# First phase of the input projection reworked: two gate blocks with the rope key columns computed directly, two gate blocks moved to the seven-product scheme, input loads spread over two DMA queues

A Trainium2 kernel in Tile, reviewed for correctness before it was run.

## The reference

~~~python
import jax, jax.numpy as jnp
from jax import lax
import numpy as np
D_MODEL = 1024
BATCH = 1
SEQ = 1024
DEPTH = 1
MLA_HEADS = 4
QK_NOPE_DIM = 128
QK_ROPE_DIM = 64
QK_DIM = QK_NOPE_DIM + QK_ROPE_DIM
V_HEAD_DIM = 128
Q_LORA_RANK = 512
KV_LORA_RANK = 256
MLA_WIDTH = MLA_HEADS * V_HEAD_DIM
ROPE_THETA = 10000.0
Q_BLOCK = 128
POOL_WINDOWS = (2, 4, 8, 16)
POOL_GROUPS = len(POOL_WINDOWS)
POOL_WIDTH = D_MODEL - MLA_WIDTH
POOL_GROUP_DIM = POOL_WIDTH // POOL_GROUPS
MIX_WIDTH = MLA_WIDTH + POOL_WIDTH
IN_SPLITS = (Q_LORA_RANK, KV_LORA_RANK, QK_ROPE_DIM, MLA_WIDTH, POOL_WIDTH, POOL_WIDTH)
IN_WIDTH = sum(IN_SPLITS)
RMS_EPS = 1e-6
LN_EPS = 1e-5
kernel_name = "hybrid_mla_multiscale_pool_deepnorm"
def rms_norm(x, g):
    xf = x.astype(jnp.float32)
    inv = lax.rsqrt(jnp.mean(xf * xf, axis=-1, keepdims=True) + RMS_EPS)
    return (xf * inv).astype(x.dtype) * g
def layer_norm(x, g, b):
    xf = x.astype(jnp.float32)
    mu = jnp.mean(xf, axis=-1, keepdims=True)
    var = jnp.mean(jnp.square(xf - mu), axis=-1, keepdims=True)
    return ((xf - mu) * lax.rsqrt(var + LN_EPS)).astype(x.dtype) * g + b
def rope_cos_sin(positions, dtype):
    half = QK_ROPE_DIM // 2
    inv_freq = ROPE_THETA ** (-jnp.arange(half, dtype=jnp.float32) / half)
    ang = positions.astype(jnp.float32)[..., None] * inv_freq
    return jnp.cos(ang).astype(dtype), jnp.sin(ang).astype(dtype)
def apply_rope(t, cos, sin):
    t1, t2 = jnp.split(t, 2, axis=-1)
    return jnp.concatenate([t1 * cos - t2 * sin, t1 * sin + t2 * cos], axis=-1)
def mla_branch(x_q, x_kv, k_rope_raw, positions, q_norm_g, w_uq, kv_norm_g, w_ukv):
    B, S, _ = x_q.shape
    cos, sin = rope_cos_sin(positions, x_q.dtype)
    q = (rms_norm(x_q, q_norm_g) @ w_uq).reshape(B, S, MLA_HEADS, QK_DIM)
    q_nope, q_rope = q[..., :QK_NOPE_DIM], q[..., QK_NOPE_DIM:]
    q_rope = apply_rope(q_rope, cos[:, :, None, :], sin[:, :, None, :])
    kv = (rms_norm(x_kv, kv_norm_g) @ w_ukv).reshape(B, S, MLA_HEADS, QK_NOPE_DIM + V_HEAD_DIM)
    k_nope, v = kv[..., :QK_NOPE_DIM], kv[..., QK_NOPE_DIM:]
    k_rope = apply_rope(k_rope_raw, cos, sin)
    scale = QK_DIM ** -0.5
    nb = S // Q_BLOCK
    qn_b = q_nope.reshape(B, nb, Q_BLOCK, MLA_HEADS, QK_NOPE_DIM).transpose(1, 0, 2, 3, 4)
    qr_b = q_rope.reshape(B, nb, Q_BLOCK, MLA_HEADS, QK_ROPE_DIM).transpose(1, 0, 2, 3, 4)
    pos_b = positions.reshape(B, nb, Q_BLOCK).transpose(1, 0, 2)
    neg = jnp.finfo(jnp.float32).min
    def attend(args):
        qn, qr, pq = args
        s = (jnp.einsum('bqhd,bkhd->bhqk', qn, k_nope)
             + jnp.einsum('bqhr,bkr->bhqk', qr, k_rope)).astype(jnp.float32) * scale
        mask = pq[:, None, :, None] >= positions[:, None, None, :]
        p = jax.nn.softmax(jnp.where(mask, s, neg), axis=-1)
        return jnp.einsum('bhqk,bkhd->bqhd', p.astype(v.dtype), v)
    o = lax.map(attend, (qn_b, qr_b, pos_b))
    return o.transpose(1, 0, 2, 3, 4).reshape(B, S, MLA_WIDTH)
def pool_branch(u, pool_w, pool_scale):
    B, S, _ = u.shape
    uf = u.astype(jnp.float32).reshape(B, S, POOL_GROUPS, POOL_GROUP_DIM)
    cs = jnp.concatenate([jnp.zeros((B, 1, POOL_GROUPS, POOL_GROUP_DIM), jnp.float32),
                          jnp.cumsum(uf, axis=1)], axis=1)
    hi = jnp.arange(S) + 1
    means = []
    for g, w in enumerate(POOL_WINDOWS):
        lo = jnp.maximum(hi - w, 0)
        cnt = (hi - lo).astype(jnp.float32)[None, :, None]
        means.append((cs[:, hi, g] - cs[:, lo, g]) / cnt)
    pooled = jnp.stack(means, axis=2) - uf
    mixed = jnp.einsum('bsgc,gcd->bsgd', pooled.astype(u.dtype), pool_w)
    return mixed.reshape(B, S, POOL_WIDTH) * pool_scale
def setup_inputs(seed: int = 0) -> dict:
    key = jax.random.key(seed)
    ks = jax.random.split(key, 12)
    beta = (8.0 * DEPTH) ** -0.25
    nrm = jax.random.normal
    return {
        "x": nrm(ks[0], (BATCH, SEQ, D_MODEL), jnp.float32),
        "positions": jnp.broadcast_to(jnp.arange(SEQ, dtype=jnp.int32), (BATCH, SEQ)),
        "w_in": nrm(ks[1], (D_MODEL, IN_WIDTH), jnp.float32) * D_MODEL ** -0.5,
        "q_norm_g": 1.0 + 0.05 * nrm(ks[2], (Q_LORA_RANK,), jnp.float32),
        "w_uq": nrm(ks[3], (Q_LORA_RANK, MLA_HEADS * QK_DIM), jnp.float32) * Q_LORA_RANK ** -0.5,
        "kv_norm_g": 1.0 + 0.05 * nrm(ks[4], (KV_LORA_RANK,), jnp.float32),
        "w_ukv": nrm(ks[5], (KV_LORA_RANK, MLA_HEADS * (QK_NOPE_DIM + V_HEAD_DIM)), jnp.float32) * KV_LORA_RANK ** -0.5,
        "pool_w": nrm(ks[6], (POOL_GROUPS, POOL_GROUP_DIM, POOL_GROUP_DIM), jnp.float32) * POOL_GROUP_DIM ** -0.5,
        "pool_scale": 1.0 + 0.1 * nrm(ks[7], (POOL_WIDTH,), jnp.float32),
        "w_out": nrm(ks[8], (MIX_WIDTH, D_MODEL), jnp.float32) * (MIX_WIDTH ** -0.5) * beta,
        "ln_g": 1.0 + 0.05 * nrm(ks[9], (DEPTH, D_MODEL), jnp.float32),
        "ln_b": 0.02 * nrm(ks[10], (DEPTH, D_MODEL), jnp.float32),
    }
def reference(x, positions, w_in, q_norm_g, w_uq, kv_norm_g, w_ukv, pool_w, pool_scale, w_out, ln_g, ln_b):
    alpha = (2.0 * DEPTH) ** 0.25
    splits = [int(c) for c in np.cumsum(IN_SPLITS)[:-1]]
    for layer in range(DEPTH):
        h = x @ w_in
        x_q, x_kv, k_rope_raw, gate_a, u_pool, gate_b = jnp.split(h, splits, axis=-1)
        y_a = mla_branch(x_q, x_kv, k_rope_raw, positions, q_norm_g, w_uq, kv_norm_g, w_ukv) * jax.nn.silu(gate_a)
        y_b = pool_branch(u_pool, pool_w, pool_scale) * jax.nn.silu(gate_b)
        mix = jnp.concatenate([y_a, y_b], axis=-1) @ w_out
        x = layer_norm(alpha * x + mix, ln_g[layer], ln_b[layer])
    return x
_drawn_inputs = setup_inputs
def setup_inputs(seed=0):
    import zlib
    import numpy as np
    out = dict(_drawn_inputs(seed))
    spreads = {}
    factors = {'q_norm_g': 8.0, 'kv_norm_g': 8.0, 'pool_scale': 3.105, 'ln_b': 2.924}
    for name, (base, spread) in spreads.items():
        noise = np.random.default_rng([zlib.crc32(name.encode()), seed]).standard_normal(out[name].shape)
        drawn = base * np.exp(spread * noise) if base else spread * noise
        out[name] = __import__('jax').numpy.asarray(drawn.astype(out[name].dtype))
    for name, factor in factors.items():
        out[name] = (out[name] * factor).astype(out[name].dtype)
    return out
~~~

## The kernel before

This version passed the check below.

Parts that the change does not touch are left out, as marked.

~~~python
import heapq
from contextlib import ExitStack
from fractions import Fraction
import concourse.bass as bass
import concourse.tile as tile
from concourse import mybir
BF16 = mybir.dt.bfloat16
F32 = mybir.dt.float32
F32R = mybir.dt.float32r
I32 = mybir.dt.int32
AF = mybir.ActivationFunctionType
ALU = mybir.AluOpType
AX = mybir.AxisListType
P = 128
S = 1024
KD = 8
NH = 4
NB = S // P
SCALE = 192.0 ** -0.5
ALPHA = 2.0 ** 0.25
RMS_EPS = 1e-6
LN_EPS = 1e-5
NEG = -(2.0 ** 120)
PI = 3.14159265358979
WINDOWS = (2, 4, 8, 16)
N_BIG = 41
N_F32 = 13
LOADED = 18700.0
SCRATCH = 1024
UNIT_ORDER = (2, 3, 4, 0, 6, 5, 1, 7)
SIDE_AT = (9, 12, 16, 28, 20, 22, 29)
TAIL = (0, 320, 512, 768, 1024)
LAG = 3
PS_KINDS = {
    "a2": (0, (0, 1)), "a1": (0, (2, 3, 4, 5)),
    "x2": (1, (1,)), "x1": (1, (2, 3, 4, 5, 0)),
    "p2": (2, (0, 1)), "p1": (2, (2, 3, 4, 5)),
}
C_ID, C_ONE, C_INV, C_CNT, C_HALF, C_END = 0, 128, 256, 257, 272, 280
C_MASK, C_ALL = 280, 408
def two_pi_parts():
    digits = "3.14159265358979323846264338327950288419716939937510582097494459230781640628620899"
    pi = Fraction(digits.replace(".", "")) / 10 ** (len(digits) - 2)
    rest, parts = 1 / (2 * pi), []
    for _ in range(5):
        e = 0
        while rest * Fraction(2) ** e < 2 ** 11:
            e += 1
        part = Fraction(int(rest * Fraction(2) ** e)) / Fraction(2) ** e
        parts.append(float(part))
        rest -= part
    return parts
INV_2PI = two_pi_parts()
class Op:
# ... lines 55 to 62 left out
class Planner:
    ENGINES = ("tensor", "vector", "scalar", "gpsimd", "sync")
    LAT = {
# ... lines 66 to 68 left out
    def __init__(self, nc, tc, plan):
        self.tc, self.plan = tc, plan
        self.ops, self.access, self.pool_of, self.pools, self.avail = [], {}, {}, {}, {}
        self.preset, self.tracked, self.static = {}, set(), None
        for e in self.ENGINES:
            setattr(self, e, Issue(self, e, getattr(nc, e)))
    def tile(self, pool, kind, count, shape, dt):
        names = self.pools.setdefault(kind, (count, []))[1]
        k = len(names)
        if self.plan is None:
            tag = f"plan{shape[1]}" if kind in PS_KINDS else kind
            t = pool.tile(shape, dt, tag=tag, bufs=1, name=f"{kind}_{k}")
        elif kind in PS_KINDS:
            b = PS_KINDS[kind][1][self.plan["slot"][kind, k]]
            t = pool.tile([P, 2, 512] if b < 2 else [P, 512], dt, tag=f"place{b}", bufs=1, name=f"{kind}_{k}")
            if b < 2 and len(shape) == 2:
                t = t[:, 0, :]
        elif kind == "f":
            t = self.static[self.plan["slot"][kind, k]]
        else:
            t = pool.tile(shape, dt, tag=f"{kind}_{self.plan['slot'][kind, k]}", bufs=1, name=f"{kind}_{k}")
# ... lines 90 to 170 left out
    def schedule(self, t0):
# ... lines 172 to 192 left out
        free = dict.fromkeys(self.ENGINES, t0)
        waiting = {e: [o for o in ops if o.eng == e and not o.open] for e in self.ENGINES}
        dma_free, table = LOADED, None
        def fresh(o):
# ... lines 197 to 221 left out
        for _ in ops:
# ... lines 223 to 255 left out
            for q in follow[o.i]:
# ... lines 257 to 262 left out
                if not q.open:
                    waiting[q.eng].append(q)
        return {
            "end": max(o.end for o in ops),
            "start": [o.start for o in ops],
            "slot": {(k, j): slot[x] for k, (_, names) in self.pools.items() for j, x in enumerate(names) if x in slot},
        }
    def issue(self):
        last = {}
        for _, o in sorted(zip(self.plan["start"], self.ops), key=lambda x: (x[0], x[1].i)):
            fn, args, kw = o.call
            ins = fn(*args, **kw).ins
            if o.eng in last:
                self.tc.add_manual_dep(
                    ins, last[o.eng],
                    mybir.DependencyInfo(mybir.DependencyClass.NoSync, mybir.DependencyReason.DATA),
                    reason="planned order",
                )
            last[o.eng] = ins.name
class Acc:
    def __init__(self, tiles):
        self.tiles = tiles
        if len(tiles) == 1:
            self.parts = [(tiles[0].rearrange("p a b -> p (a b)"), slice(0, 1024))]
        else:
            self.parts = [(tiles[0], slice(0, 512)), (tiles[1], slice(512, 1024))]
        self.banks = [(self.bank(n), slice(n * 512, n * 512 + 512)) for n in range(2)]
    def bank(self, n):
        return self.tiles[0][:, n, :] if len(self.tiles) == 1 else self.tiles[n]
class Layer:
    def __init__(self, ctx, tc, d, out, plans):
        self.tc, self.nc, self.d, self.out, self.plans = tc, tc.nc, d, out, plans
        c = ctx.enter_context(tc.tile_pool(name="const", bufs=1))
        man = ctx.enter_context(tc.tile_pool(name="man", bufs=1))
        self.cst = c.tile([P, C_END], F32, name="cst")
        self.prm = c.tile([P, 10], F32, name="prm")
        self.pp = c.tile([93, 2, 11], I32, name="pp")
        self.cmp = c.tile([93, 11], F32, name="cmp")
        self.viol = c.tile([93, 1], F32, name="viol")
        self.flag = c.tile([1, 1], I32, name="flag")
        self.warm = c.tile([P, 256], BF16, name="warm")
        self.one = c.tile([93, 1], F32, name="one")
        self.maskf = c.tile([P, 128], F32, name="maskf")
        self.small = c.tile([P, 96], F32, name="small")
        self.stats = c.tile([P, 36], F32, name="stats")
        self.ones_r = c.tile([P, 128], F32R, name="ones_r")
        self.r_parts = c.tile([P, 8], F32R, name="r_parts")
        self.lohi = c.tile([P, 2, 8], F32, name="lohi")
        self.m = [man.tile([P, S], F32, name=f"m{i}") for i in range(N_F32)]
        dram = ctx.enter_context(tc.tile_pool(name="spill", bufs=1, space=bass.MemoryType.DRAM))
        self.silu_d = [dram.tile([P, S], F32, name=f"silu_d{i}") for i in range(4)]
        self.yb_d = [dram.tile([P, S], F32, name=f"yb_d{i}") for i in range(4)]
        cst = self.cst
        self.ident = cst[:, C_ID : C_ID + 128]
        self.ones = cst[:, C_ONE : C_ONE + 128]
        self.inv = cst[:, C_INV : C_INV + 1]
        self.cnt = cst[:, C_CNT : C_CNT + 15]
        self.half = cst[:, C_HALF : C_HALF + 8]
    def start(self):
        nc, d, m = self.nc, self.d, self.m
        nc.sync.dma_start(self.pp, d["pos_pair"].rearrange("a p t -> p a t"))
        for k in range(KD):
            nc.sync.dma_start(m[8 + k // 2][:, (k % 2) * 512 : (k % 2) * 512 + 512], d["w_ga"][k])
            for c in [slice(0, 512), slice(512, 1024)] if k == 0 else [slice(0, 1024)]:
                nc.sync.dma_start(m[k][:, c], d["xt"][k][:, c])
        nc.sync.dma_start(self.cst, d["consts"][:, :C_END])
        nc.sync.dma_start(self.prm, d["params"])
        nc.sync.dma_start(self.maskf, d["consts"][:, C_END:C_ALL])
        nc.vector.memset(self.warm, 0.0)
        nc.vector.memset(self.one, 1.0)
        nc.vector.tensor_tensor(out=self.cmp, in0=self.pp[:, 0, :], in1=self.pp[:, 1, :], op=ALU.is_ge)
        nc.vector.tensor_reduce(out=self.viol, in_=self.cmp, axis=AX.X, op=ALU.add)
        with self.tc.tile_pool(name="psf", bufs=1, space=bass.MemoryType.PSUM) as pf:
            wu = pf.tile([P, 256], F32, name="warmup")
            for _ in range(8):
                nc.tensor.matmul(wu, self.warm[:, 0:128], self.warm, start=True, stop=True)
            ps = pf.tile([1, 1], F32, name="psflag")
            nc.tensor.matmul(ps, self.viol, self.one, start=True, stop=True)
            nc.vector.tensor_copy(self.flag, ps)
        return nc.values_load(self.flag[0:1, 0:1], min_val=0, max_val=1023)
    def sub(self, o, a, b):
        self.E.vector.tensor_tensor(out=o, in0=a, in1=b, op=ALU.subtract)
    def mul(self, o, a, b):
        self.E.vector.tensor_tensor(out=o, in0=a, in1=b, op=ALU.mult)
    def add(self, o, a, b):
        self.E.vector.tensor_tensor(out=o, in0=a, in1=b, op=ALU.add)
    def low(self, lo, src, hi, pool=False):
        eng = self.E.gpsimd if pool else self.E.vector
        eng.tensor_tensor(out=lo, in0=src, in1=hi.bitcast(F32), op=ALU.subtract)
    def split(self, h, l, src, pool=False):
        self.E.scalar.copy(h, src)
        self.low(l, src, h, pool)
    def split_acc(self, h, l, acc):
        for f, c in acc.parts:
            self.E.scalar.copy(h[:, c], f)
            self.low(l[:, c], f, h[:, c])
    def T(self, dt=F32R):
        return self.E.tile(self.big, "b", N_BIG, [P, S], dt)
    def F(self):
        return self.E.tile(None if self.plans else self.big, "f", N_F32, [P, S], F32)
    def acc(self):
        if self.stage == 1:
            return Acc([self.E.tile(self.ps, "x2", 1, [P, 2, 512], F32)])
        self.n_acc += 1
        if self.n_acc % 2:
            return Acc([self.E.tile(self.ps, "ap"[self.stage // 2] + "2", 2, [P, 2, 512], F32)])
        return Acc([self.bank(), self.bank()])
    def bank(self):
        kind = ("a1", "x1", "p1")[self.stage]
        return self.E.tile(self.ps, kind, len(PS_KINDS[kind][1]), [P, 512], F32)
    def mm(self, acc, w, x, nk, wk):
        for k in range(nk):
            for s, (a, b) in enumerate(((w[0], x[0][k]), (w[0], x[1][k]), (w[1], x[0][k]))):
                for n in range(2):
                    self.E.tensor.matmul(
                        acc.bank(n), a[:, wk(k)], b[:, n * 512 : n * 512 + 512],
                        start=(k == 0 and s == 0), stop=(k == nk - 1 and s == 2),
                    )
    def run(self, ctx, full):
        tc = self.tc
        tag = "full" if full else "fast"
        self.E = Planner(self.nc, tc, self.plans and self.plans[full])
        self.big = ctx.enter_context(tc.tile_pool(name=f"big_{tag}", bufs=1))
        self.ps = ctx.enter_context(tc.tile_pool(name=f"ps_{tag}", bufs=1, space=bass.MemoryType.PSUM))
        self.n_acc = self.stage = 0
        self.full = full
        E, m = self.E, self.m
        if self.plans:
            E.static = m
        E.tracked = {t.tensor.name for t in self.silu_d + self.yb_d}
        for i in range(12):
            E.preset[m[i].tensor.name] = ("f", i)
            E.pool_of[m[i].tensor.name] = "f"
        for k in range(KD):
            E.avail[m[k].tensor.name] = [(0, 512, 5100.0 + 1960.0 * k), (512, 1024, 5700.0 + 1960.0 * k)]
            if k:
                E.avail[m[k].tensor.name] = [(0, 1024, 7000.0 + 1960.0 * k)]
            E.avail.setdefault(m[8 + k // 2].tensor.name, []).append(
                ((k % 2) * 512, (k % 2) * 512 + 512, 4250.0 if k == 0 else 5750.0 + 1960.0 * k)
            )
        for t in (self.cst, self.prm):
            E.avail[t.tensor.name] = [(0, 1 << 20, 23500.0)]
        self.in_projection()
        self.up_projections()
        self.attention()
        self.out_projection()
        if self.plans is None:
            self.plan = self.E.schedule(4100.0)
        else:
            self.E.issue()
    PAIRS = (("u0", "g0"), ("u1", "g1"), ("u2", "g2"), ("u3", "g3"), ("q0", "q1"), ("q2", "q3"), ("kv0", "kv1"))
    W_IN = [n for p in PAIRS for n in p]
    def load(self, src):
        t = self.F()[:, : src.shape[1]]
        self.E.sync.dma_start(t, src)
        return t
    def load_split(self, src):
        raw, t = self.load(src), (self.T(), self.T())
        self.split(*t, raw)
        return t
    def load_pair(self, i):
        if i < len(self.PAIRS):
            self.raw[i] = [self.load(self.d["w_in"][self.W_IN.index(n)]) for n in self.PAIRS[i]]
    def prepare(self, i):
        if i >= len(self.PAIRS):
            return
        ra, rb = self.raw.pop(i)
        lo, hi = slice(0, 512), slice(512, 1024)
        h1, l1 = self.T(), self.T()
        self.split(h1, l1, ra)
        s12, s34 = self.F(), self.F()
        self.add(s12[:, lo], rb[:, lo], rb[:, hi])
        self.sub(s12[:, hi], s12[:, lo], ra[:, lo])
        self.sub(s34[:, lo], ra[:, lo], rb[:, lo])
        self.sub(s34[:, hi], ra[:, hi], s12[:, hi])
        h2, l2 = self.T(), self.T()
        self.split(h2, l2, s12)
        t = self.T()
        self.split(t[:, lo], t[:, hi], rb[:, hi])
        h3, l3 = self.T(), self.T()
        self.split(h3, l3, s34)
        self.left[i] = {
            "a11": (h1[:, lo], l1[:, lo]), "a12": (h1[:, hi], l1[:, hi]), "a22": (t[:, lo], t[:, hi]),
            "s1": (h2[:, lo], l2[:, lo]), "s2": (h2[:, hi], l2[:, hi]),
            "s3": (h3[:, lo], l3[:, lo]), "s4": (h3[:, hi], l3[:, hi]),
        }
    def multiply(self, i):
        E, left, right = self.E, self.left.pop(i), self.right
        def product(bank, a, b, first=True):
            for k in range(4):
                for s, (p, q) in enumerate(((0, 0), (0, 1), (1, 0))):
                    E.tensor.matmul(
                        bank, left[a][p][:, k * 128 : k * 128 + 128], right[b][k][q],
                        start=(first and k == 0 and s == 0), stop=(k == 3 and s == 2), skip_group_check=not first,
                    )
        c1, c2, t1, t2 = (self.F() for _ in range(4))
        lo, hi = slice(0, 512), slice(512, 1024)
        x, v = self.bank(), self.bank()
        product(x, "a11", "b11")
        E.scalar.copy(t1[:, lo], x)
        product(v, "a12", "b21")
        self.add(c1[:, lo], v, t1[:, lo])
        product(x, "s2", "t2", False)
        E.scalar.copy(t1[:, hi], x)
        y = self.bank()
        product(y, "s1", "t1")
        E.scalar.copy(t2[:, lo], y)
        product(x, "s3", "t3", False)
        E.scalar.copy(t2[:, hi], x)
        self.add(c2[:, hi], t2[:, hi], t2[:, lo])
        v = self.bank()
        product(v, "a22", "t4")
        self.sub(c2[:, lo], t2[:, hi], v)
        product(y, "s4", "b22", False)
        self.add(c1[:, hi], y, t1[:, hi])
        return c1, c2
    def right_sums(self):
        lo, hi = slice(0, 512), slice(512, 1024)
        m, right = self.m, self.right
        def put(name, j, raw):
            h, l = self.T(), self.T()
            self.split(h, l, raw)
            right.setdefault(name, []).extend((h[:, c], l[:, c]) for c in (lo, hi))
        for j in range(2):
            r1, r2, r3 = self.F(), self.F(), self.F()
            for i, c in enumerate((lo, hi)):
                a, b = m[2 * j + i], m[4 + 2 * j + i]
                self.sub(r1[:, c], a[:, hi], a[:, lo])
                self.sub(r2[:, c], b[:, hi], r1[:, c])
                self.sub(r3[:, c], b[:, hi], a[:, hi])
            put("t2", j, r2)
            put("t1", j, r1)
            put("t3", j, r3)
            for i, c in enumerate((lo, hi)):
                self.sub(r2[:, c], r2[:, c], m[4 + 2 * j + i][:, lo])
            put("t4", j, r2)
    def gate_a(self):
        E, m = self.E, self.m
        E.scalar.copy(self.cmp[:1, 0:1], self.one[:1, :])
        ga = [self.acc() for _ in range(4)]
        for _ in range(5):
            E.tensor.matmul(ga[3].bank(1)[:, 0:256], self.warm[:, 0:128], self.warm, start=True, stop=True)
        self.xs = []
        for k in range(KD):
            if k < 4 and k % 2 == 0:
                halves = [(self.T(), self.T()) for _ in range(2)]
            elif k >= 4:
                t = (self.T(), self.T())
            if k < 4:
                c = slice((k % 2) * 512, (k % 2) * 512 + 512)
                self.xs.append([(h[:, c], l[:, c]) for h, l in halves])
            else:
                self.xs.append([tuple(x[:, n * 512 : n * 512 + 512] for x in t) for n in range(2)])
            if k % 2 == 0:
                gh, gl = self.T(), self.T()
            c = slice((k % 2) * 512, (k % 2) * 512 + 512)
            raw = m[8 + k // 2][:, c]
            (E.scalar.copy if k else E.vector.tensor_copy)(gh[:, c], raw)
            if k < 4:
                for n, (h, l) in enumerate(self.xs[k]):
                    src = m[k][:, n * 512 : n * 512 + 512]
                    (E.vector.tensor_copy if k == 0 else E.scalar.copy)(h, src)
                for n, (h, l) in enumerate(self.xs[k]):
                    self.low(l, m[k][:, n * 512 : n * 512 + 512], h)
            else:
                self.split(*t, m[k])
            self.low(gl[:, c], raw, gh[:, c])
            def mm(j, s, banks=(0, 1)):
                w, x = ((gh, 0), (gh, 1), (gl, 0))[s]
                c0 = c.start + j * 128
                for n in banks:
                    E.tensor.matmul(
                        ga[j].bank(n), w[:, c0 : c0 + 128], self.xs[k][n][x],
                        start=(k == 0 and s == 0), stop=(k == KD - 1 and s == 2),
                    )
            if k == 0:
                for n in range(2):
                    for j in range(4):
                        mm(j, 0, (n,))
                for s in (1, 2):
                    for j in range(4):
                        mm(j, s)
            elif k < KD - 1:
                for s in range(3):
                    for j in range(4):
                        mm(j, s)
            else:
                for j in range(4):
                    for s in range(3):
                        mm(j, s)
        xs = self.xs
        self.right = {
            "b11": [xs[k][0] for k in range(4)], "b21": [xs[k][0] for k in range(4, 8)],
            "b22": [xs[k][1] for k in range(4, 8)],
        }
        E.vector.tensor_copy(self.ones_r, self.ones)
        kr = self.load(self.d["w_kr"])
        self.w_kr = self.T()
        tv = self.w_kr.rearrange("p (k c) -> p k c", k=8)
        r = kr.rearrange("p (k c) -> p k c", k=8)
        E.scalar.copy(tv[:, :, 0:64], r)
        self.low(tv[:, :, 64:128], r, tv[:, :, 0:64])
        self.right_sums()
        self.load_pair(0)
        self.prepare(0)
        self.load_pair(1)
        for j in range(4):
            t = self.F()
            for f, c in ga[j].parts:
                E.scalar.activation(t[:, c], f, AF.Silu)
            E.sync.dma_start(self.silu_d[j], t)
    def k_rope_raw(self):
        acc, kt = self.acc(), self.F()
        for k in range(KD):
            for s in range(2):
                for b in range(2):
                    self.E.tensor.matmul(
                        acc.bank(b), self.w_kr[:, k * 128 : k * 128 + 128], self.xs[k][b][s],
                        start=(k == 0 and s == 0), stop=(k == KD - 1 and s == 1),
                    )
        for f, c in acc.parts:
            self.E.scalar.copy(kt[0:64, c], f[64:128, :])
            self.add(kt[0:64, c], f[0:64, :], kt[0:64, c])
        self.kt = kt
    def tables(self):
        E = self.E
        pi = self.F()
        posi, ints = pi[:, 0:256].bitcast(I32), pi[:, 256:512].bitcast(I32)
        for c in range(4):
            E.sync.dma_start(
                posi[32 * c : 32 * c + 32, :], self.d["pos"][:, 256 * c : 256 * c + 256].partition_broadcast(32)
            )
        w = self.F()
# ... lines 596 to 600 left out
        E.vector.tensor_copy(ah, ang)
        self.low(al, ang, ah)
        first = True
        for c in INV_2PI:
            for a in (ah.bitcast(F32), al.bitcast(F32)):
# ... lines 606 to 609 left out
                if not first:
                    self.add(turns, turns, fr)
                first = False
        sc = self.sc = pi[:, 512:1024]
        for off, o in ((0.0, 0), (0.25, 256)):
            E.vector.tensor_scalar(out=turn, in0=turns, scalar1=off, scalar2=None, op0=ALU.add)
            E.vector.tensor_copy(ints, turn)
            self.sub(fr, turn, ints)
            E.vector.tensor_scalar(out=fr, in0=fr, scalar1=-0.4999999, scalar2=0.4999999, op0=ALU.max, op1=ALU.min)
            E.scalar.activation(sc[:, o : o + 256], fr, AF.Sin, scale=2.0 * PI)
    def spread(self):
        E, sc = self.E, self.sc
        self.cos4, self.sin4 = self.F(), self.F()
        for c in range(4):
            for r in range(4):
                for t, o in ((self.sin4, 0), (self.cos4, 256)):
                    E.sync.dma_start(
                        t[32 * r : 32 * r + 32, 256 * c : 256 * c + 256], sc[32 * c : 32 * c + 32, o : o + 256]
                    )
    def rstd(self, squares, inv_n, dst, mult=None):
        E, tmp = self.E, self.small[:, 80:88]
        h, l, own = self.T(), self.T(), self.F()
        self.split(h, l, squares)
        acc = self.acc()
        for i, t in enumerate((h, l)):
            for n in range(2):
                E.tensor.matmul(
                    acc.bank(n), self.ones_r, t[:, n * 512 : n * 512 + 512], start=(i == 0), stop=(i == 1)
                )
        for f, c in acc.parts:
            nb = f.shape[1] // 128
            self.mul(
                own[:, c].rearrange("p (b c) -> p b c", c=128), f.rearrange("p (b c) -> p b c", c=128),
                self.ident.unsqueeze(1).to_broadcast([P, nb, 128]),
            )
        E.vector.tensor_reduce(out=tmp, in_=own.rearrange("p (b c) -> p b c", c=128), axis=AX.X, op=ALU.add)
        E.vector.tensor_scalar(out=tmp, in0=tmp, scalar1=inv_n, scalar2=RMS_EPS, op0=ALU.mult, op1=ALU.add)
        E.gpsimd.tensor_tensor(out=dst, in0=tmp, in1=self.half, op=ALU.pow)
# ... lines 648 to 680 left out
    def k_rope(self):
# ... lines 682 to 684 left out
        self.mul(kb[0:32, :], kt[32:64, :], sin4[32:64, :])
        self.mul(kb[32:64, :], kt[0:32, :], sin4[0:32, :])
        self.sub(ka[0:32, :], ka[0:32, :], kb[0:32, :])
        self.add(ka[32:64, :], ka[32:64, :], kb[32:64, :])
        self.kk = (self.T(), self.T())
        h, l = self.kk
        self.split(h[0:64, :], l[0:64, :], ka[0:64, :])
        for t in self.kk:
            self.E.sync.dma_start(t[64:128, :].bitcast(F32), t[0:64, :].bitcast(F32))
    def pool_window(self, g):
        E, small = self.E, self.small
        w, u = WINDOWS[g], self.u[g]
        cur, step = u, 1
        bufs = [self.F() for _ in range(1 if w == 2 else 2)]
        i = 0
        while step < w:
            o = bufs[i % 2]
            i += 1
            self.add(o[:, step:], cur[:, step:], cur[:, : S - step])
            E.gpsimd.tensor_copy(o[:, :step], cur[:, :step])
            cur, step = o, step * 2
        pl = self.F()
        E.vector.scalar_tensor_tensor(out=pl, in0=cur, scalar=1.0 / w, in1=u, op0=ALU.mult, op1=ALU.subtract)
# ... lines 708 to 710 left out
        self.pooled[g] = (self.T(), self.T())
        self.split(*self.pooled[g], pl)
    def pool_mix(self, g):
        acc = self.acc()
        h, l = self.pooled[g]
        self.mm(acc, self.wpool, ([h], [l]), 1, lambda k: slice(g * 128, g * 128 + 128))
        y = self.silu_b.pop(g)
        for f, c in acc.parts:
            self.E.vector.scalar_tensor_tensor(
                out=y[:, c], in0=f, scalar=self.prm[:, 6 + g : 7 + g], in1=y[:, c], op0=ALU.mult, op1=ALU.mult,
            )
        self.E.sync.dma_start(self.yb_d[g], y)
    def split_queries(self):
        E, prm = self.E, self.prm
        self.cq = ([], [])
        self.q_sq, sq = self.F(), self.F()
        for j in range(4):
            h, l = self.T(), self.T()
            self.cq[0].append(h)
            self.cq[1].append(l)
            g, raw = prm[:, j : j + 1], self.q_raw[j]
            E.scalar.activation(h, raw, AF.Identity, scale=g)
            E.vector.scalar_tensor_tensor(
                out=l, in0=raw, scalar=g, in1=h.bitcast(F32), op0=ALU.mult, op1=ALU.subtract
            )
            E.scalar.activation(sq if j else self.q_sq, raw, AF.Square)
            if j:
                self.add(self.q_sq, sq, self.q_sq)
    def in_projection(self):
        E = self.E
        self.u, self.silu_b, self.pooled, self.kv_raw, self.q_raw = {}, {}, {}, {}, {}
        self.right, self.left, self.raw = {}, {}, {}
        self.gate_a()
        self.stage = 1
        self.k_rope_raw()
        wp = self.T()
        self.wpool = (wp[:, 0:512], wp[:, 512:1024])
        self.split(*self.wpool, self.load(self.d["pool_w"]))
        for i, (n, _) in enumerate(self.PAIRS):
            self.load_pair(i + 2)
            self.prepare(i + 1)
            c1, c2 = self.multiply(i)
            if n[0] == "u":
                self.u[i] = c1
                self.silu_b[i] = c2
                E.scalar.activation(c2, c2, AF.Silu)
                self.pool_window(i)
            elif n[0] == "q":
                self.q_raw[int(n[1])], self.q_raw[int(n[1]) + 1] = c1, c2
            else:
                self.kv_raw = (c1, c2)
            if 1 <= i <= 4:
                self.pool_mix(i - 1)
            if i == 3:
                self.tables()
            if i == 5:
                self.split_queries()
                self.spread()
        self.kv_sq, sq = self.F(), self.F()
        E.scalar.activation(self.kv_sq, self.kv_raw[0], AF.Square)
        E.scalar.activation(sq, self.kv_raw[1], AF.Square)
        self.add(self.kv_sq, self.kv_sq, sq)
        self.stage = 2
    def up_projections(self):
        E = self.E
        w = {0: self.load_split(self.d["w_uq"][1])}
        self.q, self.k = [], []
        def uq(acc, w, j):
            o = (j % 2) * 512
            self.mm(acc, w, self.cq, 4, lambda k: slice(o + k * 128, o + k * 128 + 128))
        def head(h):
            acc = self.acc()
            uq(acc, w[h // 2], h)
            self.q.append((self.T(), self.T()))
            self.split_acc(*self.q[h], acc)
        w[1] = self.load_split(self.d["w_uq"][2])
# ... lines 787 to 790 left out
        self.kv_norm_b()
        t1, t2 = self.acc(), self.acc()
        uq(t1, w_r, 0)
        uq(t2, w_r, 1)
        ra, rb, rc, rd = (self.F() for _ in range(4))
        cos4, sin4 = self.cos4, self.sin4
        for f, c in t1.parts:
            self.mul(ra[:, c], f, cos4[:, c])
            self.mul(rc[:, c], f, sin4[:, c])
        for f, c in t2.parts:
            self.mul(rb[:, c], f, sin4[:, c])
            self.mul(rd[:, c], f, cos4[:, c])
        self.sub(ra, ra, rb)
        self.add(rc, rc, rd)
        parts = []
        for r in (ra, rc):
            parts.append((self.T(), self.T()))
            self.split(*parts[-1], r)
        self.k_rope()
        w_uk = self.load_split(self.d["w_uk"])
        self.qs = [self.T() for _ in range(NH)]
        for h in range(NH):
            for i, t in enumerate((parts[0][0], parts[1][0], parts[0][1], parts[1][1])):
                E.sync.dma_start(
                    self.qs[h][32 * i : 32 * i + 32, :].bitcast(F32), t[32 * h : 32 * h + 32, :].bitcast(F32)
                )
# ... lines 817 to 821 left out
        for h in range(NH):
            acc = self.acc()
            self.mm(acc, w_uk, self.ck, 2, lambda k: slice(h * 256 + k * 128, h * 256 + k * 128 + 128))
            self.k.append((self.T(), self.T()))
            self.split_acc(*self.k[h], acc)
# ... lines 827 to 853 left out
    def attention(self):
# ... lines 855 to 861 left out
        if full:
# ... lines 863 to 866 left out
            pc = E.tile(self.big, "pc", 1, [P, 3, 8], I32)
# ... lines 868 to 874 left out
        def scores(t):
# ... lines 876 to 878 left out
            W = max(nk // chunks, 256)
            if chunks == 1:
                ps = self.bank().rearrange("p (a b) -> p a b", a=1)
            else:
                ps = E.tile(self.ps, "p2", 2, [P, 2, 512], F32)
# ... lines 884 to 970 left out
        N = len(units)
# ... lines 972 to 1013 left out
    WO_ORDER = (4, 5, 6, 7, 0, 1, 2, 3)
# ... lines 1015 to 1018 left out
    def wo_split(self, n, pool=False):
# ... lines 1020 to 1022 left out
        self.split(*self.wo[k], raw, pool)
    def out_mm(self, parts, s, n):
        k = self.WO_ORDER[n]
        a, w = self.ya[k] if k < 4 else self.yb[k - 4], self.wo[k]
        for q, (i, j) in enumerate(((0, 0), (0, 1), (1, 0))):
            for f, c in parts:
# ... lines 1029 to 1031 left out
                )
    def norm(self, s, parts, tail=False):
        E, small, ln_g, ln_b = self.E, self.small, self.ln_g, self.ln_b
        z, o = self.xs.pop(s), self.F()
# ... lines 1036 to 1072 left out
    def out_projection(self):
        E = self.E
# ... lines 1075 to 1084 left out
        for n in range(8):
            if n >= (0 if self.full else 3):
                self.wo_split(n)
            for s in range(4):
                self.out_mm(accs[s].banks, s, n)
                if n == 7:
                    self.norm(s, accs[s].parts)
                    x_load(s + 3)
        for s in range(4, NB):
            if s < NB - 1:
                acc = self.acc()
                for n in range(8):
                    self.out_mm(acc.banks, s, n)
                self.norm(s, acc.parts)
                x_load(s + 3)
            else:
                parts = [(self.bank(), slice(0, 512))]
                parts += [(self.bank()[:, 0:256], slice(c, c + 256)) for c in (512, 768)]
                for part in parts:
                    for n in range(8):
                        self.out_mm([part], s, n)
                self.norm(s, parts, tail=True)
def plan(parts, full):
    tc, d, out = parts
    tc.__enter__()
    layer = Layer(ExitStack(), tc, d, out, None)
    layer.run(ExitStack(), full)
    return layer.plan
def program(tc, d, out, build, mode="both"):
    plans = {full: plan(build(), full) for full in (False, True) if mode == "both" or full == (mode == "full")}
    with ExitStack() as ctx:
        layer = Layer(ctx, tc, d, out, plans)
# ... lines 1117 to 1124 left out
        with rising.Else():
            with ExitStack() as c:
                layer.run(c, True)
def constants():
    import jax.numpy as jnp
    import numpy as np
    c = np.zeros((P, C_ALL), np.float32)
    c[:, C_ID : C_ID + 128] = np.eye(P)
    c[:, C_ONE : C_ONE + 128] = 1.0
    freq = np.asarray(10000.0 ** (-jnp.arange(32, dtype=jnp.float32) / 32))
    c[:, C_INV] = np.tile(freq, 4)
    c[:, C_CNT : C_CNT + 15] = 1.0 / np.arange(1, 16)
    c[:, C_HALF : C_HALF + 8] = -0.5
    c[:, C_MASK : C_MASK + 128] = np.where(np.arange(P)[:, None] >= np.arange(P)[None, :], 0.0, NEG)
    return c
def layouts(inp):
    import numpy as np
    A = {k: np.asarray(v) for k, v in inp.items()}
    C = np.ascontiguousarray
    x = A["x"][0]
    pos = A["positions"]
    w = A["w_in"]
    def blocks(w, k):
        return w.reshape(k, P, -1).transpose(1, 0, 2).reshape(P, -1)
    base = {"q": 0, "kv": 512, "u": 1344, "g": 1856}
    tiles = []
    for n in Layer.W_IN:
        c0 = base[n.rstrip("0123")] + 128 * int(n[-1])
        tiles.append(blocks(w[:, c0 : c0 + 128], KD))
    uq = A["w_uq"].reshape(512, NH, 192)
    t1 = uq[:, :, 128:160].reshape(512, 128)
    t2 = uq[:, :, 160:192].reshape(512, 128)
    uqt = [blocks(t, 4) for t in [t1, t2] + [uq[:, h, :128] for h in range(NH)]]
    ukv = A["w_ukv"].reshape(256, NH, 256)
    p = pos[0]
    return {
        "xt": C(x.T.reshape(KD, P, S)),
        "x": C(x),
        "w_ga": C(w[:, 832:1344].reshape(KD, P, 512)),
        "w_in": C(np.stack(tiles)),
        "w_kr": C(blocks(w[:, 768:832], KD)),
        "w_uq": C(np.stack([np.concatenate(uqt[2 * i : 2 * i + 2], 1) for i in range(3)])),
        "w_uk": C(np.concatenate([blocks(ukv[:, h, :128], 2) for h in range(NH)], 1)),
        "w_uv": C(blocks(ukv[:, :, 128:].reshape(256, 512), 2)),
        "pool_w": C(A["pool_w"].transpose(1, 0, 2).reshape(P, 512)),
        "w_out": C(A["w_out"].reshape(KD, P, S)),
        "params": C(np.concatenate([
            A["q_norm_g"].reshape(4, P).T, A["kv_norm_g"].reshape(2, P).T, A["pool_scale"].reshape(4, P).T], 1)),
        "ln": C(np.concatenate([A["ln_g"], A["ln_b"]], 0)),
        "pos": C(pos),
        "pos_pair": C(np.stack([p[:-1].reshape(93, 11), p[1:].reshape(93, 11)])),
        "pos_col": C(p.reshape(NB, P).T),
        "consts": constants(),
    }
def kernel(**inputs):
# ... lines 1180 to 1184 left out
    def build():
        nc = _bacc.Bacc("TRN2", target_bir_lowering=False, num_devices=1, dynamic_dma_scratch_size=SCRATCH)
        d = {
            k: nc.dram_tensor(k, v.shape, _mybir.dt.from_np(v.dtype), kind="ExternalInput").ap()
            for k, v in arrays.items()
        }
        out = nc.dram_tensor("out", (S, 1024), F32, kind="ExternalOutput").ap()
# ... lines 1192 to 1195 left out
    r = _run(tc.nc, [arrays], core_ids=[0])
    return r.results[0]["out"].reshape(1, S, 1024)
~~~

## The change

The opening phase, which runs while the inputs arrive, is made smaller. Only gate blocks a0 and a1 and the 64 rope key columns are multiplied directly, as 320 weight columns per K block, and gate blocks a2 and a3 become the first pair of the seven-product (Winograd) scheme. The separate rope key pass and its weight load go away. The first x block is loaded from the Scalar queue beside the weights, the activation table and the PE are warmed before the branch, and the planner's arrival estimates follow the smaller load.

~~~diff
--- before.py
+++ after.py
@@ -24,9 +24,9 @@
 PI = 3.14159265358979
 WINDOWS = (2, 4, 8, 16)
 N_BIG = 41
 N_F32 = 13
-LOADED = 18700.0
+LOADED = 18300.0
 SCRATCH = 1024
 UNIT_ORDER = (2, 3, 4, 0, 6, 5, 1, 7)
 SIDE_AT = (9, 12, 16, 28, 20, 22, 29)
 TAIL = (0, 320, 512, 768, 1024)
@@ -319,28 +319,35 @@
         self.cnt = cst[:, C_CNT : C_CNT + 15]
         self.half = cst[:, C_HALF : C_HALF + 8]
     def start(self):
         nc, d, m = self.nc, self.d, self.m
+        for c in (slice(0, 512), slice(512, 1024)):
+            nc.scalar.dma_start(m[0][:, c], d["xt"][0][:, c])
         nc.sync.dma_start(self.pp, d["pos_pair"].rearrange("a p t -> p a t"))
         for k in range(KD):
-            nc.sync.dma_start(m[8 + k // 2][:, (k % 2) * 512 : (k % 2) * 512 + 512], d["w_ga"][k])
-            for c in [slice(0, 512), slice(512, 1024)] if k == 0 else [slice(0, 1024)]:
-                nc.sync.dma_start(m[k][:, c], d["xt"][k][:, c])
+            nc.sync.dma_start(self.w_first(k), d["w_ga"][k])
+            if k:
+                nc.sync.dma_start(m[k], d["xt"][k])
         nc.sync.dma_start(self.cst, d["consts"][:, :C_END])
         nc.sync.dma_start(self.prm, d["params"])
         nc.sync.dma_start(self.maskf, d["consts"][:, C_END:C_ALL])
         nc.vector.memset(self.warm, 0.0)
         nc.vector.memset(self.one, 1.0)
+        nc.scalar.copy(self.stats[:1, 0:1], self.one[:1, :])
         nc.vector.tensor_tensor(out=self.cmp, in0=self.pp[:, 0, :], in1=self.pp[:, 1, :], op=ALU.is_ge)
         nc.vector.tensor_reduce(out=self.viol, in_=self.cmp, axis=AX.X, op=ALU.add)
         with self.tc.tile_pool(name="psf", bufs=1, space=bass.MemoryType.PSUM) as pf:
             wu = pf.tile([P, 256], F32, name="warmup")
-            for _ in range(8):
+            for _ in range(12):
                 nc.tensor.matmul(wu, self.warm[:, 0:128], self.warm, start=True, stop=True)
             ps = pf.tile([1, 1], F32, name="psflag")
             nc.tensor.matmul(ps, self.viol, self.one, start=True, stop=True)
+            for _ in range(3):
+                nc.tensor.matmul(wu, self.warm[:, 0:128], self.warm, start=True, stop=True)
             nc.vector.tensor_copy(self.flag, ps)
         return nc.values_load(self.flag[0:1, 0:1], min_val=0, max_val=1023)
+    def w_first(self, k):
+        return self.m[8 + k // 3][:, (k % 3) * 320 : (k % 3) * 320 + 320]
     def sub(self, o, a, b):
         self.E.vector.tensor_tensor(out=o, in0=a, in1=b, op=ALU.subtract)
     def mul(self, o, a, b):
         self.E.vector.tensor_tensor(out=o, in0=a, in1=b, op=ALU.mult)
@@ -389,29 +396,28 @@
         E, m = self.E, self.m
         if self.plans:
             E.static = m
         E.tracked = {t.tensor.name for t in self.silu_d + self.yb_d}
-        for i in range(12):
+        for i in range(11):
             E.preset[m[i].tensor.name] = ("f", i)
             E.pool_of[m[i].tensor.name] = "f"
         for k in range(KD):
-            E.avail[m[k].tensor.name] = [(0, 512, 5100.0 + 1960.0 * k), (512, 1024, 5700.0 + 1960.0 * k)]
-            if k:
-                E.avail[m[k].tensor.name] = [(0, 1024, 7000.0 + 1960.0 * k)]
-            E.avail.setdefault(m[8 + k // 2].tensor.name, []).append(
-                ((k % 2) * 512, (k % 2) * 512 + 512, 4250.0 if k == 0 else 5750.0 + 1960.0 * k)
+            E.avail[m[k].tensor.name] = [(0, 1024, 5600.0 + 1720.0 * k)]
+            E.avail.setdefault(m[8 + k // 3].tensor.name, []).append(
+                ((k % 3) * 320, (k % 3) * 320 + 320, 4700.0 if k < 2 else 4600.0 + 1720.0 * k)
             )
+        E.avail[m[0].tensor.name] = [(0, 512, 4700.0), (512, 1024, 5400.0)]
         for t in (self.cst, self.prm):
-            E.avail[t.tensor.name] = [(0, 1 << 20, 23500.0)]
+            E.avail[t.tensor.name] = [(0, 1 << 20, 22500.0)]
         self.in_projection()
         self.up_projections()
         self.attention()
         self.out_projection()
         if self.plans is None:
             self.plan = self.E.schedule(4100.0)
         else:
             self.E.issue()
-    PAIRS = (("u0", "g0"), ("u1", "g1"), ("u2", "g2"), ("u3", "g3"), ("q0", "q1"), ("q2", "q3"), ("kv0", "kv1"))
+    PAIRS = (("a2", "a3"), ("u0", "g0"), ("u1", "g1"), ("u2", "g2"), ("u3", "g3"), ("q0", "q1"), ("q2", "q3"), ("kv0", "kv1"))
     W_IN = [n for p in PAIRS for n in p]
     def load(self, src):
         t = self.F()[:, : src.shape[1]]
         self.E.sync.dma_start(t, src)
@@ -461,10 +467,16 @@
         product(x, "a11", "b11")
         E.scalar.copy(t1[:, lo], x)
         product(v, "a12", "b21")
         self.add(c1[:, lo], v, t1[:, lo])
+        if i == 0:
+            y = self.bank()
+            product(y, "s4", "b22")
+            E.scalar.copy(c1[:, hi], y)
         product(x, "s2", "t2", False)
         E.scalar.copy(t1[:, hi], x)
+        if i == 0:
+            self.add(t1[:, hi], t1[:, hi], c1[:, hi])
         y = self.bank()
         product(y, "s1", "t1")
         E.scalar.copy(t2[:, lo], y)
         product(x, "s3", "t3", False)
@@ -472,8 +484,11 @@
         self.add(c2[:, hi], t2[:, hi], t2[:, lo])
         v = self.bank()
         product(v, "a22", "t4")
         self.sub(c2[:, lo], t2[:, hi], v)
+        if i == 0:
+            self.add(c1[:, hi], t2[:, lo], t1[:, hi])
+            return c1, c2
         product(y, "s4", "b22", False)
         self.add(c1[:, hi], y, t1[:, hi])
         return c1, c2
     def right_sums(self):
@@ -497,12 +512,11 @@
                 self.sub(r2[:, c], r2[:, c], m[4 + 2 * j + i][:, lo])
             put("t4", j, r2)
     def gate_a(self):
         E, m = self.E, self.m
-        E.scalar.copy(self.cmp[:1, 0:1], self.one[:1, :])
-        ga = [self.acc() for _ in range(4)]
-        for _ in range(5):
-            E.tensor.matmul(ga[3].bank(1)[:, 0:256], self.warm[:, 0:128], self.warm, start=True, stop=True)
+        accs = [self.acc() for _ in range(3)]
+        for _ in range(2):
+            E.tensor.matmul(accs[1].bank(1)[:, 0:256], self.warm[:, 0:128], self.warm, start=True, stop=True)
         self.xs = []
         for k in range(KD):
             if k < 4 and k % 2 == 0:
                 halves = [(self.T(), self.T()) for _ in range(2)]
@@ -512,79 +526,68 @@
                 c = slice((k % 2) * 512, (k % 2) * 512 + 512)
                 self.xs.append([(h[:, c], l[:, c]) for h, l in halves])
             else:
                 self.xs.append([tuple(x[:, n * 512 : n * 512 + 512] for x in t) for n in range(2)])
-            if k % 2 == 0:
-                gh, gl = self.T(), self.T()
-            c = slice((k % 2) * 512, (k % 2) * 512 + 512)
-            raw = m[8 + k // 2][:, c]
-            (E.scalar.copy if k else E.vector.tensor_copy)(gh[:, c], raw)
-            if k < 4:
+            w = self.T()
+            raw, wh, wl = self.w_first(k), w[:, 0:320], w[:, 384:640]
+            narrow = w[:, 256:384]
+            if k == 0:
+                E.vector.tensor_copy(wh, raw)
                 for n, (h, l) in enumerate(self.xs[k]):
-                    src = m[k][:, n * 512 : n * 512 + 512]
-                    (E.vector.tensor_copy if k == 0 else E.scalar.copy)(h, src)
-                for n, (h, l) in enumerate(self.xs[k]):
-                    self.low(l, m[k][:, n * 512 : n * 512 + 512], h)
+                    E.scalar.copy(h, m[k][:, n * 512 : n * 512 + 512])
+                self.low(self.xs[k][0][1], m[k][:, 0:512], self.xs[k][0][0])
+                self.low(wl, raw[:, 0:256], wh[:, 0:256])
+                self.low(self.xs[k][1][1], m[k][:, 512:1024], self.xs[k][1][0])
+                self.low(narrow[:, 64:128], raw[:, 256:320], narrow[:, 0:64])
             else:
-                self.split(*t, m[k])
-            self.low(gl[:, c], raw, gh[:, c])
-            def mm(j, s, banks=(0, 1)):
-                w, x = ((gh, 0), (gh, 1), (gl, 0))[s]
-                c0 = c.start + j * 128
-                for n in banks:
-                    E.tensor.matmul(
-                        ga[j].bank(n), w[:, c0 : c0 + 128], self.xs[k][n][x],
-                        start=(k == 0 and s == 0), stop=(k == KD - 1 and s == 2),
-                    )
+                E.scalar.copy(wh, raw)
+                if k < 4:
+                    for n, (h, l) in enumerate(self.xs[k]):
+                        E.scalar.copy(h, m[k][:, n * 512 : n * 512 + 512])
+                    self.low(wl, raw[:, 0:256], wh[:, 0:256])
+                    self.low(narrow[:, 64:128], raw[:, 256:320], narrow[:, 0:64])
+                    for n, (h, l) in enumerate(self.xs[k]):
+                        self.low(l, m[k][:, n * 512 : n * 512 + 512], h)
+                else:
+                    self.low(wl, raw[:, 0:256], wh[:, 0:256])
+                    self.low(narrow[:, 64:128], raw[:, 256:320], narrow[:, 0:64])
+                    self.split(*t, m[k])
+            def mm(j, s, n):
+                if j == 2:
+                    a, x, last = narrow, s, 1
+                else:
+                    a, x, last = (wh, wh, wl)[s][:, j * 128 : j * 128 + 128], (0, 1, 0)[s], 2
+                E.tensor.matmul(
+                    accs[j].bank(n), a, self.xs[k][n][x],
+                    start=(k == 0 and s == 0), stop=(k == KD - 1 and s == last),
+                )
             if k == 0:
-                for n in range(2):
-                    for j in range(4):
-                        mm(j, 0, (n,))
-                for s in (1, 2):
-                    for j in range(4):
-                        mm(j, s)
-            elif k < KD - 1:
-                for s in range(3):
-                    for j in range(4):
-                        mm(j, s)
+                steps = [(j, 0, 0) for j in (0, 1)] + [(j, 0, 1) for j in (0, 1)] + [(j, 1, 0) for j in (0, 1)]
+                steps += [(j, 2, n) for n in range(2) for j in (0, 1)] + [(2, 0, n) for n in range(2)]
+                steps += [(2, 1, 0)] + [(j, 1, 1) for j in (0, 1, 2)]
             else:
-                for j in range(4):
-                    for s in range(3):
-                        mm(j, s)
+                steps = [(j, s, n) for s in range(3) for j in (0, 1, 2) if j < 2 or s < 2 for n in range(2)]
+            for step in steps:
+                mm(*step)
         xs = self.xs
         self.right = {
             "b11": [xs[k][0] for k in range(4)], "b21": [xs[k][0] for k in range(4, 8)],
             "b22": [xs[k][1] for k in range(4, 8)],
         }
         E.vector.tensor_copy(self.ones_r, self.ones)
-        kr = self.load(self.d["w_kr"])
-        self.w_kr = self.T()
-        tv = self.w_kr.rearrange("p (k c) -> p k c", k=8)
-        r = kr.rearrange("p (k c) -> p k c", k=8)
-        E.scalar.copy(tv[:, :, 0:64], r)
-        self.low(tv[:, :, 64:128], r, tv[:, :, 0:64])
-        self.right_sums()
         self.load_pair(0)
         self.prepare(0)
+        self.right_sums()
         self.load_pair(1)
-        for j in range(4):
+        for j in range(2):
             t = self.F()
-            for f, c in ga[j].parts:
+            for f, c in accs[j].parts:
                 E.scalar.activation(t[:, c], f, AF.Silu)
             E.sync.dma_start(self.silu_d[j], t)
-    def k_rope_raw(self):
-        acc, kt = self.acc(), self.F()
-        for k in range(KD):
-            for s in range(2):
-                for b in range(2):
-                    self.E.tensor.matmul(
-                        acc.bank(b), self.w_kr[:, k * 128 : k * 128 + 128], self.xs[k][b][s],
-                        start=(k == 0 and s == 0), stop=(k == KD - 1 and s == 1),
-                    )
-        for f, c in acc.parts:
-            self.E.scalar.copy(kt[0:64, c], f[64:128, :])
-            self.add(kt[0:64, c], f[0:64, :], kt[0:64, c])
-        self.kt = kt
+        self.kt = self.F()
+        for f, c in accs[2].parts:
+            E.scalar.copy(self.kt[0:64, c], f[64:128, :])
+            self.add(self.kt[0:64, c], f[0:64, :], self.kt[0:64, c])
     def tables(self):
         E = self.E
         pi = self.F()
         posi, ints = pi[:, 0:256].bitcast(I32), pi[:, 256:512].bitcast(I32)
@@ -741,30 +744,33 @@
         self.u, self.silu_b, self.pooled, self.kv_raw, self.q_raw = {}, {}, {}, {}, {}
         self.right, self.left, self.raw = {}, {}, {}
         self.gate_a()
         self.stage = 1
-        self.k_rope_raw()
         wp = self.T()
         self.wpool = (wp[:, 0:512], wp[:, 512:1024])
         self.split(*self.wpool, self.load(self.d["pool_w"]))
         for i, (n, _) in enumerate(self.PAIRS):
             self.load_pair(i + 2)
             self.prepare(i + 1)
             c1, c2 = self.multiply(i)
-            if n[0] == "u":
-                self.u[i] = c1
-                self.silu_b[i] = c2
+            if n[0] == "a":
+                for j, c in ((2, c1), (3, c2)):
+                    E.scalar.activation(c, c, AF.Silu)
+                    E.sync.dma_start(self.silu_d[j], c)
+            elif n[0] == "u":
+                self.u[i - 1] = c1
+                self.silu_b[i - 1] = c2
                 E.scalar.activation(c2, c2, AF.Silu)
-                self.pool_window(i)
+                self.pool_window(i - 1)
             elif n[0] == "q":
                 self.q_raw[int(n[1])], self.q_raw[int(n[1]) + 1] = c1, c2
             else:
                 self.kv_raw = (c1, c2)
-            if 1 <= i <= 4:
-                self.pool_mix(i - 1)
-            if i == 3:
+            if 2 <= i <= 5:
+                self.pool_mix(i - 2)
+            if i == 4:
                 self.tables()
-            if i == 5:
+            if i == 6:
                 self.split_queries()
                 self.spread()
         self.kv_sq, sq = self.F(), self.F()
         E.scalar.activation(self.kv_sq, self.kv_raw[0], AF.Square)
@@ -1145,9 +1151,9 @@
     pos = A["positions"]
     w = A["w_in"]
     def blocks(w, k):
         return w.reshape(k, P, -1).transpose(1, 0, 2).reshape(P, -1)
-    base = {"q": 0, "kv": 512, "u": 1344, "g": 1856}
+    base = {"q": 0, "kv": 512, "a": 832, "u": 1344, "g": 1856}
     tiles = []
     for n in Layer.W_IN:
         c0 = base[n.rstrip("0123")] + 128 * int(n[-1])
         tiles.append(blocks(w[:, c0 : c0 + 128], KD))
@@ -1159,11 +1165,10 @@
     p = pos[0]
     return {
         "xt": C(x.T.reshape(KD, P, S)),
         "x": C(x),
-        "w_ga": C(w[:, 832:1344].reshape(KD, P, 512)),
+        "w_ga": C(np.concatenate([w[:, 832:1088], w[:, 768:832]], 1).reshape(KD, P, 320)),
         "w_in": C(np.stack(tiles)),
-        "w_kr": C(blocks(w[:, 768:832], KD)),
         "w_uq": C(np.stack([np.concatenate(uqt[2 * i : 2 * i + 2], 1) for i in range(3)])),
         "w_uk": C(np.concatenate([blocks(ukv[:, h, :128], 2) for h in range(NH)], 1)),
         "w_uv": C(blocks(ukv[:, :, 128:].reshape(256, 512), 2)),
         "pool_w": C(A["pool_w"].transpose(1, 0, 2).reshape(P, 512)),
~~~

## The check

The check is the build for the chip, then a run in the instruction-level simulator with its race detector on. The run must end, and the outputs must be finite and agree with the reference within bounds. The ways it can end:

A. it passes
B. a data race: two accesses to the same memory (SBUF, PSUM or DRAM) that nothing orders, a PSUM bank conflict among them
C. a semaphore race: a wait that different increments can meet, or an increment or clear that is not ordered with a wait and can change what the wait sees
D. deadlock or hang: instructions wait on each other for ever, whether the build finds the cycle, the simulator stops, or the run times out
E. NaN or inf turns up in an output or on the way
F. wrong values: finite, but they differ from the reference by more than the check allows
G. a read of memory that was never written or still holds another tile's data, or an access out of bounds
H. the build refuses the kernel: no space, an operand or instruction that the hardware rules do not allow, or a check of the builder such as low-precision accumulation
I. the chip stops the program with an error

## The review, before the run

**Weight layout.** `w_ga` is now columns 832:1088 followed by 768:832, that is a0, a1 and the rope key, reshaped to (8, 128, 320). `w_first(k)` places up to three blocks per tile in m[8], m[9] and m[10] at offsets 0, 320 and 640, so they do not overlap. In each `w`, `wh` is 0:320, `narrow` is 256:384 and `wl` is 384:640. The low half of the rope key goes to 320:384. Every column a matmul reads is written first, by an instruction with F32R output.

**Accumulation groups.** For k=0, the steps of j=0,1 cover s=0,1,2 on both banks. Those of j=2 cover s=0,1 on both banks. Each bank sees s=0 first, which carries `start`. For k=7, `last` is 2 for j<2 and 1 for j=2, so every group closes. Each group owns a whole bank. The warm-up into `accs[1].bank(1)` precedes that bank's real `start` on the same engine. The Trainium skill's PSUM page says a start clears the written bits of the whole bank, so nothing of the warm-up survives.

**Rope key.** Rows 0:64 hold wh·x and rows 64:128 hold wl·x, and `self.kt` adds them. These are the same products as in the removed `k_rope_raw`.

**Pair 0.** U2 = P1+P6 goes to `t1[:, hi]`, which then adds P3 held in `c1[:, hi]`. The final `self.add(c1[:, hi], t2[:, lo], t1[:, hi])` adds P5, giving P1+P6+P3+P5 = C12. C11, C21 and C22 are unchanged. `c1` is a2 and `c2` is a3, and they go to `silu_d[2]` and `silu_d[3]`. `base["a"] = 832` with block numbers 2 and 3 selects the right columns.

**Index shifts.** The shifted uses are `u[i - 1]`, `silu_b[i - 1]`, `pool_window(i - 1)`, `pool_mix(i - 2)` for i=2..5, tables at 4 and queries at 6. All match eight pairs. `load_pair` and `prepare` still stop at the length of `PAIRS`.

**F32 slots (13).** Eleven are preset. After the K loop m0..m7 remain, which is 8. Pair 0 adds 2 and `s12`, `s34` add 2, a peak of 12. `right_sums` needs 8+3. Later pool stages peak near 9.

**Big slots (41).** The K loop uses 16+8. Afterwards 12 x halves, 16 right sums, 7 left tiles and the pool weights make 36. `prepare(1)` adds 7, giving 43. The first two products of pair 0 release its `h1` and `l1`, and they wait for nothing in `prepare(1)`. The old version had the same squeeze.

**PSUM.** Stage 0 uses two double places and two single banks. Pair 0 draws five banks from `x1`, which has five places, and at most x, v and one y need to be live together to make progress. Three accumulators instead of four flip the parity of `n_acc` in stage 2. The visible consumers iterate `acc.parts` or `acc.banks`, and both forms already alternated. Four held accumulators are still two doubles and four singles. The last row wants three singles while row 5 may hold two, which means a wait and no cycle.

**Start.** The two Scalar-queue DMAs fill disjoint halves of m[0], and the framework derives their waits. The three late matmuls into `wu` use a different bank from `ps`, which VectorE reads. The next user of that bank is again the PE, and the skill's TensorE page says matmuls complete in program order. The copy into `stats[:1, 0:1]` reads the memset `one`, and the framework orders it before the later norms.

**Numerics.** Gates a2 and a3 now have the same error as gate_b, which already passed through this scheme. The rope key is unchanged.

**Least trust.** The hidden part of the planner deserves it: how it hands places 4 and 5, now unused in stage 0, to later stages, and whether hidden stage 2 code assumes the old parity. The visible code gives no reason for either to break.

A 0.82, B 0.03, C 0.02, D 0.05, E 0.01, F 0.03, G 0.02, H 0.02, I 0.00

Forecast: A

## The result

The version passed the check.

## An earlier try

An earlier version of this change read memory that it had not written, or went out of bounds:

~~~text
RuntimeError: Attempt to read data for sbuf tensor cmp_64 (id: 9) accessed memory that's uninitialized
~~~

From that version to this one:

~~~diff
--- before.py
+++ after.py
@@ -316,29 +316,29 @@
         self.ident = cst[:, C_ID : C_ID + 128]
         self.ones = cst[:, C_ONE : C_ONE + 128]
         self.inv = cst[:, C_INV : C_INV + 1]
         self.cnt = cst[:, C_CNT : C_CNT + 15]
         self.half = cst[:, C_HALF : C_HALF + 8]
     def start(self):
         nc, d, m = self.nc, self.d, self.m
         for c in (slice(0, 512), slice(512, 1024)):
             nc.scalar.dma_start(m[0][:, c], d["xt"][0][:, c])
-        nc.scalar.copy(self.cmp[:1, 0:1], self.cmp[:1, 1:2])
         nc.sync.dma_start(self.pp, d["pos_pair"].rearrange("a p t -> p a t"))
         for k in range(KD):
             nc.sync.dma_start(self.w_first(k), d["w_ga"][k])
             if k:
                 nc.sync.dma_start(m[k], d["xt"][k])
         nc.sync.dma_start(self.cst, d["consts"][:, :C_END])
         nc.sync.dma_start(self.prm, d["params"])
         nc.sync.dma_start(self.maskf, d["consts"][:, C_END:C_ALL])
         nc.vector.memset(self.warm, 0.0)
         nc.vector.memset(self.one, 1.0)
+        nc.scalar.copy(self.stats[:1, 0:1], self.one[:1, :])
         nc.vector.tensor_tensor(out=self.cmp, in0=self.pp[:, 0, :], in1=self.pp[:, 1, :], op=ALU.is_ge)
         nc.vector.tensor_reduce(out=self.viol, in_=self.cmp, axis=AX.X, op=ALU.add)
         with self.tc.tile_pool(name="psf", bufs=1, space=bass.MemoryType.PSUM) as pf:
             wu = pf.tile([P, 256], F32, name="warmup")
             for _ in range(12):
                 nc.tensor.matmul(wu, self.warm[:, 0:128], self.warm, start=True, stop=True)
             ps = pf.tile([1, 1], F32, name="psflag")
             nc.tensor.matmul(ps, self.viol, self.one, start=True, stop=True)
             for _ in range(3):
~~~

## Which parts matter

Each of these was run through the same check:

- the change without its part at lines 28 to 333 (from `LOADED = 18700.0`) of the kernel before: was refused by the build ("AssertionError: in_.size() = 40960, out.size() = 65536 in_.shape = (128, 320), out.shape = (128, 512) /   line 1197, in kernel: program(tc, d, out, build) /   line 1120, in program: drops = layer.start()")

## Why

**What the runs decide.** The version passed. Two runs mark where it could have failed.

**The table warm-up.** The earlier try issued `nc.scalar.copy(self.cmp[:1, 0:1], self.cmp[:1, 1:2])` near the top of `start()`. Nothing had written `cmp` there, because the `tensor_tensor` that fills it comes later in code order. The tool reported a read of uninitialised `cmp_64`.

The passing version has `nc.scalar.copy(self.stats[:1, 0:1], self.one[:1, :])` after `nc.vector.memset(self.one, 1.0)`. The source now has an earlier writer, and the framework adds the cross-engine wait. The same line above the memset would again read an unwritten tile (not run).

**Weight width.** With only the part at lines 28 to 333 left out, the build stops in `layer.start()`: shape (128, 320) against (128, 512). The host layout of `w_ga` and the loads in `start()` therefore have to move together. In the full change `w_first(k)` gives 320 columns at offsets 0, 320 and 640 of m[8] to m[10], which matches `reshape(KD, P, 320)` and `for i in range(11)`.

**Columns inside `w`.** `wh` is 0:320. `narrow` is 256:384, of which `narrow[:, 64:128]` is written separately at 320:384. `wl` starts at 384. Starting `wl` at 320 would have overlapped the low half of the rope key and given wrong values (not run).

**Accumulation.** `last` is 1 for j = 2 and 2 otherwise, and every bank meets s = 0 first at k = 0. The two warm-up matmuls land in `accs[1].bank(1)` before that bank's real `start`. By the Trainium skill's PSUM page, a start clears the written bits of the bank in the quadrants that the matmul writes, here all four. The warm-up values are therefore overwritten.

**Pair 0.** Its P3, `product(y, "s4", "b22")`, needs no right-hand sum, so it runs early in a bank of its own. It is copied to `c1[:, hi]` and added to P1+P6 in `t1[:, hi]`. The last add then writes P5 plus that sum over `c1[:, hi]`. Without the `return c1, c2`, pair 0 would run on into the shared tail. There `product(y, "s4", "b22", False)` accumulates P3 onto P5 in bank `y`, and the add after it would count P3 twice (not run).

**Index shifts.** A new first pair moves every later index: `u[i - 1]`, `silu_b[i - 1]`, `pool_window(i - 1)`, `pool_mix(i - 2)`, the tables at 4 and the queries at 6. A `pool_window` or query index left unshifted would use the wrong window or a missing key (not run). `base["a"] = 832` with block numbers 2 and 3 selects columns 1088 to 1343, the ones removed from `w_ga`.

**Not settled.** The scheduling and slot code of the planner is largely left out. That 43 large tiles in code order fit 41 slots by waiting is shown only by the finished build and run. The arrival numbers in `E.avail` and `LOADED` steer the planned order. The pass does not show that they are accurate.

## On a chip

The pass does not show that the rework is faster: the Trainium skill's DMA page says DMAs issued from different engines run on the same 16 DMA engines, so the Scalar queue saves only issue time, and its TensorE page describes a free-running activity window behind the clock that the warm-up matmuls aim at. Nothing shown covers a run on a chip, so agreement of the values there is open too.

## The review in hindsight

The forecast of A was right. The steps that decided it were the term-by-term sum for pair 0, "giving P1+P6+P3+P5 = C12", and the column map of `wh`, `narrow` and `wl`. The review also noted that the copy into `stats` "reads the memset `one`", which is exactly what the earlier try lacked.

One sentence leaves out a step: "The next user of that bank is again the PE". The bank of `wu` and the places of the later PSUM pool are assigned by the allocator, and no printed line fixes which place follows it. The statement still holds as far as the code is printed, because every PSUM tile whose first write is shown gets it from a matmul, whichever place that tile has. The forecast did not depend on it, since the framework tracks those accesses.

## What to carry to other kernels

When a warm-up or dummy instruction is moved earlier, check that the tile it reads has a writer earlier in code order; the value may be irrelevant, but the read is still checked. When a host-side layout changes width, follow it through every load and slice that consumes it, because leaving out one part here stopped the build. When a matmul is placed in a bank before its real accumulation group, look for the `start` that clears the bits of that bank in every quadrant the group writes.
